# A change to a kernel

A Trainium2 kernel in raw Bass. Each change is traced through the code before it is run; then its result is given, and at the end why.

## The inputs

From the reference program:

~~~python
D_MODEL = 1024
BATCH = 1
SEQ = 256
DEPTH = 1
DEC_BATCH = 8
DEC_SEQ = 1
PAST_LEN = 2048
PAGE_SIZE = 128
A_GROUPS = ((128, 1), (512, 4), (2048, 16))
N_A_GROUPS = len(A_GROUPS)
A_HEADS = 8
A_HEAD_DIM = 64
A_ROT_DIM = A_HEAD_DIM // 4
A_BAND = 128
A_SCALE = A_HEAD_DIM ** -0.5
ROPE_THETA = 500000.0
R_HEADS = 4
R_QK_DIM = D_MODEL // R_HEADS
R_V_DIM = 2 * R_QK_DIM
R_CHUNK = 128
R_THETA = 10000.0
D_FF = ((8 * D_MODEL // 3 + 127) // 128) * 128
EPS = 1e-6
NEG = -1e30
A_QKV_W = N_A_GROUPS * A_HEADS * A_HEAD_DIM
R_QK_W = R_HEADS * R_QK_DIM
R_V_W = R_HEADS * R_V_DIM
SPLIT_SIZES = (A_QKV_W, A_QKV_W, A_QKV_W, R_QK_W, R_QK_W, R_V_W, R_V_W, D_MODEL, D_MODEL)
SPLIT_POINTS = tuple(sum(SPLIT_SIZES[:i + 1]) for i in range(len(SPLIT_SIZES) - 1))
D_IN = sum(SPLIT_SIZES)
kernel_name = 'hybrid_dilated_retention_macaron_step'
_drawn_inputs = setup_inputs
def setup_inputs(seed: int = 0) -> dict:
    key = jax.random.key(seed)
    ks = jax.random.split(key, 19)
    f32 = jnp.float32
    def nrm(k, shape, scale):
        return jax.random.normal(k, shape, f32) * scale
    def gain(k, n):
        return 1.0 + 0.05 * jax.random.normal(k, (DEPTH, n), f32)
    kv_tail = (2, A_HEADS, A_HEAD_DIM)
    return {
        'x_prompt': nrm(ks[0], (BATCH, SEQ, D_MODEL), 1.0),
        'x_sample': nrm(ks[1], (DEC_BATCH, DEC_SEQ, D_MODEL), 1.0),
        'cache_kv_a0': nrm(ks[2], (DEPTH, DEC_BATCH, min(A_GROUPS[0][0], PAST_LEN)) + kv_tail, 1.0),
        'cache_kv_a1': nrm(ks[3], (DEPTH, DEC_BATCH, min(A_GROUPS[1][0], PAST_LEN)) + kv_tail, 1.0),
        'cache_kv_a2': nrm(ks[4], (DEPTH, DEC_BATCH, min(A_GROUPS[2][0], PAST_LEN)) + kv_tail, 1.0),
        'state_ret': nrm(ks[5], (DEPTH, DEC_BATCH, R_HEADS, R_QK_DIM, R_V_DIM), 0.5),
        'ffn1_norm': gain(ks[6], D_MODEL),
        'ffn1_in': nrm(ks[7], (DEPTH, D_MODEL, 2 * D_FF), D_MODEL ** -0.5),
        'ffn1_out': nrm(ks[8], (DEPTH, D_FF, D_MODEL), D_FF ** -0.5),
        'mix_norm': gain(ks[9], D_MODEL),
        'w_in': nrm(ks[10], (DEPTH, D_MODEL, D_IN), D_MODEL ** -0.5),
        'a_q_norm': gain(ks[11], A_HEAD_DIM),
        'a_k_norm': gain(ks[12], A_HEAD_DIM),
        'w_pa': nrm(ks[13], (DEPTH, A_HEADS * A_HEAD_DIM, D_MODEL), (A_HEADS * A_HEAD_DIM) ** -0.5),
        'w_pb': nrm(ks[14], (DEPTH, R_V_W, D_MODEL), R_V_W ** -0.5),
        'w_o': nrm(ks[15], (DEPTH, D_MODEL, D_MODEL), D_MODEL ** -0.5),
        'ffn2_norm': gain(ks[16], D_MODEL),
        'ffn2_in': nrm(ks[17], (DEPTH, D_MODEL, 2 * D_FF), D_MODEL ** -0.5),
        'ffn2_out': nrm(ks[18], (DEPTH, D_FF, D_MODEL), D_FF ** -0.5),
    }
def setup_inputs(seed=0):
    import zlib
    import numpy as np
    out = dict(_drawn_inputs(seed))
    spreads = {}
    factors = {'a_q_norm': 8.0, 'ffn2_norm': 3.014}
    for name, (base, spread) in spreads.items():
        noise = np.random.default_rng([zlib.crc32(name.encode()), seed]).standard_normal(out[name].shape)
        drawn = base * np.exp(spread * noise) if base else spread * noise
        out[name] = jnp.asarray(drawn.astype(out[name].dtype))
    for name, factor in factors.items():
        out[name] = (out[name] * factor).astype(out[name].dtype)
    return out
~~~

## The kernel

This version passes the check below. Parts that the changes do not touch are left out, as marked.

~~~python
from contextlib import ExitStack
import numpy as np
import concourse.bass as bass
from concourse import mybir
F32 = mybir.dt.float32
F32R = mybir.dt.float32r
ALU = mybir.AluOpType
ACT = mybir.ActivationFunctionType
AX = mybir.AxisListType
P = 128
D = 1024
KD = D // P
S = 256
# ... lines 14 to 19 left out
G = len(GROUPS)
AH, AE = 8, 64
AW = AH * AE
AT = G * AW // P
RH, RQ, RV = 4, 256, 512
EPS = 1e-6
NEG = -1e30
SCALE = AE ** -0.5
# ... lines 28 to 37 left out
class Phase:
    def __init__(self, index):
        self.kind, self.quads, self.per_quad, self.owner = PHASES[index]
        self.q0 = sum(p[1] for p in PHASES[:index])
        self.out0 = sum(p[1] * p[2] for p in PHASES[:index] if p[3] == self.owner)
        self.previous = PHASES[index - 1][3] if index else self.owner
        self.previous_out = sum(p[1] * p[2] for p in PHASES[:index] if p[3] == self.previous)
QUADS = sum(p[1] for p in PHASES)
# ... lines 46 to 67 left out
def build_tables():
# ... lines 69 to 74 left out
    half = AE // 8
    inv = (np.float32(500000.0) ** (-np.arange(half, dtype=np.float32) / np.float32(half))).astype(np.float32)
    ang = (pos[None, :] * inv[:, None]).astype(np.float32).astype(np.float64)
    cos_a, sin_a = np.ones((P, T)), np.zeros((P, T))
    for base in (0, AE):
        for r in range(2):
            cos_a[base + r * half:base + (r + 1) * half] = np.cos(ang)
            sin_a[base + r * half:base + (r + 1) * half] = (-1.0 if r == 0 else 1.0) * np.sin(ang)
# ... lines 83 to 85 left out
    head[:AE, 2 * (AT - 1)] = 1.0
    head[AE:, 2 * (AT - 1) + 1] = 1.0
# ... lines 88 to 96 left out
    for g, (_, dil) in enumerate(GROUPS):
# ... lines 98 to 110 left out
    put("blocks", np.kron(np.eye(2), np.ones((AE, AE))))
# ... lines 112 to 125 left out
def trunk_step(nc, xT, tables, gains, w16, w11, cache0, cache1, cache2, state_in,
               yT, kT_out, v_out, ret_out, kv0_out, kv1_out, kv2_out, state_out):
    caches, kv_outs = (cache0, cache1, cache2), (kv0_out, kv1_out, kv2_out)
    with ExitStack() as ctx:
# ... lines 130 to 132 left out
            t = nc.alloc_sbuf_tensor_at(name, [P] + shape, dtype, offset=place["at"])
# ... lines 134 to 157 left out
        def at(name, offset, shape, dtype=F32):
            return nc.alloc_sbuf_tensor_at(name, [P] + shape, dtype, offset=arena + offset)
# ... lines 160 to 173 left out
        pair = at("pair", 58368, [2, 2, T])
# ... lines 175 to 179 left out
        o_ret = [at(f"o_ret{i}", a, [4, S]) for i, a in enumerate((74624, 58368))]
# ... lines 181 to 183 left out
        s_new = [at(f"s_new{i}", a, [2, RV]) for i, a in enumerate((104064, 85248))]
        state = [at(f"state{i}", a, [2 * RV]) for i, a in enumerate((0, 4096, 8192, 12288, 104064, 66816, 70912, 75008))]
        qk = at("qk", 41472, [2 * AT, T])
        v_tok = at("v_tok", 66816, [2, G * AW])
        vk_s = at("vk_s", 79104, [G * AW])
        v_s, k_s = vk_s[0:B, :], vk_s[32:32 + B, :]
        keyT = [at(f"keyT{i}", a, [AW]) for i, a in enumerate((87296, 89344, square_at - arena))]
# ... lines 191 to 201 left out
        spare = tab_at + 4 * (oa_at + 4 * T)
        obh = at("obh", 0, [RH * 4, T], F32R)
        blk = at("blk", 16896, [AT * 160])
        q_blk = blk[:, 0:AT * 144].rearrange("p (t x) -> p t x", t=AT)
        own_blk = blk[:, AT * 144:].rearrange("p (t x) -> p t x", t=AT)
        dec_p = at("dec_p", 17664, [G * P + G])
        dec_pT = at("dec_pT", 19232, [G, 64])
        dec_own = at("dec_own", 20000, [G, P])
        dec_diag = at("dec_diag", 21536, [G, P])
        dec_m = at("dec_m", 23072, [4])
        att_m = at("att_m", 24032, [2, 4])
        probT = at("probT", 16896, [2, 6 * P])
        gate_b = at("gate_b", 99584, [KD, T])
# ... lines 215 to 221 stand in the diff
        oal = at("oal", 28800, [4, T], F32R)
        merge_a = at("merge_a", 91392, [2, T])
        merge = at("merge", 93504, [2, T])
        def const(name, rows=P):
            a, b = TABLES[name]
            return tab[0:rows, a:b]
        ident, ones, blocks, head = const("ident"), const("ones"), const("blocks"), const("head")
        eps = const("eps")
        oa = tab[:, oa_at:oa_at + 4 * T].rearrange("p (n t) -> p n t", n=4)
        sel = nc.alloc_sbuf_tensor_at("sel", [P, AT * P], F32R, offset=tab_at + 4 * TABLES["cos_r"][0])
        acc = [ctx.enter_context(nc.psum_tensor(f"acc{i}", [P, 512], F32)) for i in range(2)]
        att4 = ctx.enter_context(nc.psum_tensor("att4", [P, 4, 512], F32))
        acc += [att4[:, 0], att4[:, 1]]
        aux45 = att4[:, 2:4]
        aux67 = ctx.enter_context(nc.psum_tensor("aux67", [P, 2, 512], F32))
        bank4, bank5, bank6, bank7 = aux45[:, 0], aux45[:, 1], aux67[:, 0], aux67[:, 1]
# ... lines 238 to 276 left out
        v_turned, v_out_sem, vs_out = sem("v_turned"), sem("v_tok_out"), sem("v_s_out")
# ... lines 278 to 288 left out
        dec_pe, dec_dve, dec_act, dec_v_done, v_own_done = sem("dec_pe"), sem("dec_dve"), sem("dec_act"), sem("dec_v_done"), sem("v_own_done")
        att_scores, att_masked, att_negmax = sem("att_scores"), sem("att_masked"), sem("att_negmax")
        att_exp, att_prob = sem("att_exp"), sem("att_prob")
        att_turned, att_turned_out = sem("att_turned"), sem("att_turned_out")
        att_pv, att_out = sem("att_pv"), sem("att_out")
# ... lines 294 to 301 left out
        for q in range(QUADS):
            for s in range(2):
                n = 2 * q + s
                kind = "11" if KIND_OF[q] == "fo" else "16"
                unit16[n] = (kind, sum(1 for v in unit16.values() if v[0] == kind))
# ... lines 307 to 318 left out
        def hi(act, n):
# ... lines 320 to 322 left out
            nc.scalar.activation(wh[n % HI_RING][:, 0:slot_size(n)], raw[n % RAW_RING][:, 0:slot_size(n)],
                                 ACT.Copy).then_inc(hi_done, 1)
# ... lines 325 to 357 left out
        def pe_wide_half(pe, ph, qq, j, wait_x=None, between=None):
# ... lines 359 to 364 left out
            for k in range(KD):
                if wait_x is not None:
                    wait_x(k)
                for step in (between or {}).get(k, ()):
# ... lines 369 to 393 left out
        def dve_first_sum(dve, step):
# ... lines 395 to 398 left out
            elif step == 2:
# ... lines 400 to 408 left out
        def pe_norm(pe, r):
# ... lines 410 to 412 left out
            nc.tensor.matmul(bank4[:, 0:T], ones, square_sum[:], start=True, stop=True).then_inc(sum_psum, 1)
        def act_x_hi(act, r, m):
            col = r * KD + m
            nc.scalar.activation(xh[:, m], x[:, m], ACT.Copy, scale=gain[:, col:col + 1]).then_inc(xh_done, 1)
# ... lines 417 to 421 left out
        def act_rms(act, r):
            act.wait_ge(sum_psum, r + 1)
            nc.scalar.activation(rms[:], bank4[:, 0:T], ACT.Sqrt, bias=eps, scale=1.0 / D).then_inc(rms_done, 1)
# ... lines 425 to 436 left out
        def act_normed_hi(act, k):
            act.wait_ge(normed_done, k + 1)
            nc.scalar.activation(hh[:, k], normed[:, k % 2], ACT.Copy).then_inc(normed_hi, 1)
# ... lines 440 to 507 left out
        def act_rr_quad(act, ph, qq, which):
            for j in range(4):
# ... lines 510 to 521 left out
                nc.scalar.activation(pair[:, head % 2, j % 2], acc[j][:, 0:T], ACT.Copy,
                                     scale=1.0 if which == 0 else RQ ** -0.5).then_inc(out_of["act"], 1)
        def turn_head(eng, ops, ph, head, which):
# ... lines 525 to 538 left out
            ops.tensor_tensor(turned[:, t0], pair[:, head % 2, p], cos, ALU.mult).then_inc(step, 1)
            ops.tensor_tensor(turned[:, t0 + 1], pair[:, head % 2, q_], sin, ALU.mult).then_inc(step, 1)
# ... lines 541 to 546 left out
        VKIND = {"vr": (vT_ret, 2, v_ret, vs_ret, vr_turned, vr_out, vrs_out),
                 "v": (vT, 4, v_tok, v_s, v_turned, v_out_sem, vs_out)}
        def act_v_tile(act, ph, t):
# ... lines 550 to 553 left out
            nc.scalar.activation(src[:, t % ring], acc[t % 4][:, 0:T], ACT.Copy).then_inc(out_of["act"], 1)
        def v_rows(ph, t):
            return aux45[:, t % 2, 0:S] if ph.kind == "vr" else bank5[:, 0:S]
        def v_sample_rows(ph, t):
            return aux45[0:B, t % 2, S:S + P] if ph.kind == "vr" else bank5[0:B, S:S + P]
        def act_v_small(act, ph, t):
            _, _, _, small, _, big_out, small_out = VKIND[ph.kind]
            act.wait_ge(big_out, t + 1)
            nc.scalar.activation(small[0:B, t * P:(t + 1) * P], v_sample_rows(ph, t), ACT.Copy).then_inc(small_out, 1)
# ... lines 563 to 567 left out
        def pe_v_tile(pe, ph, t):
# ... lines 569 to 574 left out
            rows = v_rows(ph, t)
            nc.tensor.transpose(rows[:, 0:P], src[:, t % ring, 0:P], ident)
            nc.tensor.transpose(rows[:, P:2 * P], src[:, t % ring, P:S], ident)
# ... lines 578 to 581 left out
        def pe_ret_a(pe, h):
# ... lines 583 to 586 left out
            for c in range(2):
                for p in range(2):
                    last = nc.tensor.transpose(bank5[:, (2 * c + p) * P:(2 * c + p + 1) * P],
                                               kr[:, 2 * h + p, c * P:(c + 1) * P], ident)
            last.then_inc(kt_psum, 1)
            for p in range(2):
                nc.tensor.matmul(bank4[:, 0:S], kr[:, 2 * h + p, 0:P], qr[:, 2 * h + p, 0:S],
                                 start=p == 0, stop=p == 1)
            for p in range(2):
                last = nc.tensor.matmul(bank4[:, S:S + P], kr[:, 2 * h + p, P:S], qr[:, 2 * h + p, P:S],
                                        start=p == 0, stop=p == 1)
            last.then_inc(a_psum, 1)
        def act_ret_k(act, h):
# ... lines 600 to 602 left out
            for c in range(2):
                col = TABLES["kdec"][0] + 2 * h + c
                nc.scalar.activation(k_dec[:, c], bank5[:, c * 2 * P:(c + 1) * 2 * P], ACT.Copy,
                                     scale=tab[:, col:col + 1]).then_inc(kdec_done, 1)
        def dve_ret_a(dve, h):
# ... lines 608 to 610 left out
            nc.vector.tensor_tensor(a_dec[:, 0:S], bank4[:, 0:S], decay(h, 0, S), ALU.mult).then_inc(adec_done, 1)
            nc.vector.tensor_tensor(a_dec[:, S:S + P], bank4[:, S:S + P], decay(h, 0, P),
# ... lines 613 to 623 left out
        def act_ret_o(act, h):
# ... lines 625 to 628 left out
            nc.scalar.activation(o_ret[h % 2][:], src, ACT.Copy)
# ... lines 630 to 635 left out
        def pe_ret_sum(pe, h):
            pe.wait_ge(osum_done, h + 1)
            pe.wait_ge(kdec_done, 2 * h + 2)
            nc.tensor.matmul(bank5[:, 0:S], ones, o_sum[:], start=True, stop=True).then_inc(oms_psum, 1)
        def act_ret_rms(act, h):
# ... lines 641 to 643 left out
            nc.scalar.activation(o_rms[:], bank5[:, 0:S], ACT.Sqrt, bias=eps, scale=1.0 / RV).then_inc(orms_done, 1)
# ... lines 645 to 665 left out
        def act_ret_state(act, h):
# ... lines 667 to 669 left out
            for p in range(2):
                nc.scalar.activation(s_new[h % 2][:, p], aux67[:, p], ACT.Copy).then_inc(snew_out, 1)
# ... lines 672 to 679 left out
        def act_qk_evac(act, ph, qq, j):
# ... lines 681 to 687 left out
            nc.scalar.activation(qk[:, t], acc[j][:, 0:T], ACT.Copy,
                                 scale=gain[:, col:col + 1]).then_inc(out_of["act"], 1)
        def qk_ms(which):
            return bank5[:, which * S:(which + 1) * S]
# ... lines 692 to 699 left out
        def act_qk_rms(act, which):
# ... lines 701 to 703 left out
            nc.scalar.activation(qk_rinv[0:32], qk_ms(which)[0:32], ACT.Sqrt, bias=eps[0:32],
                                 scale=1.0 / AE).then_inc(qk_rms_done, 1)
# ... lines 706 to 708 left out
        def act_qk_rhi(act, which):
# ... lines 710 to 712 left out
            nc.scalar.activation(qk_rhl[0:32], qk_rinv[0:32], ACT.Copy).then_inc(qk_rhi, 1)
# ... lines 714 to 717 left out
        def pe_qk_samples(pe):
            pe.wait_ge(qk_sq_s, 2 * AT)
            pe.wait_ge(qk_rms_done, 1)
            nc.tensor.matmul(bank5[:, 0:2 * AT * B], blocks, sq_s, start=True, stop=True).then_inc(qks_ms, 1)
        def act_qk_samples(act):
            act.wait_ge(qks_ms, 1)
            nc.scalar.activation(rinv_s, bank5[:, 0:2 * AT * B], ACT.Sqrt, bias=eps,
                                 scale=1.0 / AE).then_inc(qks_rms, 1)
# ... lines 726 to 749 left out
        def pe_qk_spread(pe, u):
# ... lines 751 to 753 left out
            for n in range(2):
                i = (2 * u + n) % AT
                last = nc.tensor.matmul(bank4[:, n * S:(n + 1) * S], sel[:, i * P:(i + 1) * P], qk_rhl[:], start=True, stop=True)
            last.then_inc(qk_spread, 1)
        def dve_qk_norm(dve, u):
# ... lines 759 to 761 left out
            nc.vector.tensor_tensor(two, two, bank4[:].rearrange("p (n t) -> p n t", n=2), ALU.mult).then_inc(qk_done, 1)
# ... lines 763 to 780 left out
        def act_pick(act, b):
            if b:
                act.wait_ge(vb_psum, RH * b)
            nc.scalar.activation(picked[:], pick[:, b:b + 1], ACT.Copy).then_inc(picked_done, 1)
        def pe_state_v(pe, b, h):
# ... lines 786 to 789 left out
            nc.tensor.matmul(bank6[:, :], picked[:, 0:1].to_broadcast([P, P]), vr_hl[:, h * RV:(h + 1) * RV], start=True, stop=True).then_inc(vb_psum, 1)
        def act_state(act, b, h):
# ... lines 792 to 794 left out
            nc.scalar.activation(state_of(s)[:], state_of(s)[:], ACT.Copy, scale=tab[:, g0:g0 + 1]).then_inc(state_scaled, 1)
        def dve_state(dve, b, h):
# ... lines 797 to 799 left out
            for p in range(2):
                half = state_of(s)[:, p * RV:(p + 1) * RV]
                nc.vector.scalar_tensor_tensor(half, bank6[:, :], kr_s[:, 2 * h + p, b:b + 1], half,
                                               ALU.mult, ALU.add).then_inc(state_new, 1)
        def pe_state_o(pe, b, h):
            s = 4 * b + h
            pe.wait_ge(state_new, 2 * s + 2)
            for p in range(2):
                for e in range(4):
                    last = nc.tensor.matmul(bank7[32 * e:32 * e + B, h * P:(h + 1) * P], q_own[:, 2 * h + p, b],
# ... lines 810 to 813 left out
        def act_state_rows(act):
            act.wait_ge(os_psum, B * RH)
            nc.scalar.activation(o_rows[:], bank7, ACT.Copy).then_inc(os_rows, 1)
        def pe_state_turn(pe):
            pe.wait_ge(os_rows, 1)
            for h in range(RH):
                last = nc.tensor.transpose(bank7[:, h * P:(h + 1) * P], o_rows[:, h * P:(h + 1) * P], ident)
            last.then_inc(os_turned, 1)
        def act_state_o(act):
            act.wait_ge(os_turned, 1)
            src = bank7[:].rearrange("p (h e r) -> p h e r", h=RH, e=4)[:, :, :, 0:B]
            nc.scalar.activation(o_s[:].rearrange("p (h e) b -> p h e b", e=4), src, ACT.Copy).then_inc(os_out, 1)
        def pe_samples_rows(pe, n):
            if n:
                pe.wait_ge(qks_out, n)
            for i in range(4):
                last = nc.tensor.transpose(bank6[0:B, i * P:(i + 1) * P], qk[:, AT + 4 * n + i, S:T], ident)
            last.then_inc(qks_psum, 1)
        def act_samples_rows(act, n):
            act.wait_ge(qks_psum, n + 1)
            nc.scalar.activation(k_s[:, n * AW:(n + 1) * AW], bank6[0:B], ACT.Copy).then_inc(qks_out, 1)
        def pe_scores(pe, i):
            pair, qb = i // 2, i % 2
            if i:
                pe.wait_ge(att_masked, 2 * i)
            else:
                pe.wait_ge(out_of["act"], p_gb.out0 + KD)
            keys = (qb + 1) * P
            for n in range(G):
                for r in range(2):
                    rows = slice(r * AE, (r + 1) * AE)
                    t = 4 * n + pair
                    c = (n % 2 + 1) * S
                    last = nc.tensor.matmul(att4[:, 2 * r + n // 2, c - keys:c], qk[rows, t, qb * P:(qb + 1) * P],
                                            qk[rows, AT + t, 0:keys], start=True, stop=True)
            last.then_inc(att_scores, 1)
        def att_view(t, qb):
            return t[:, :, P:2 * P] if qb == 0 else t
        def dve_scores(dve, i, r):
            qb, n = i % 2, 2 * i + r
            dve.wait_ge(att_scores, i + 1)
            if i:
                dve.wait_ge(att_turned, n - 1)
            else:
                dve.wait_ge(dec_v_done, 2 * G)
            scores = att4[:, 2 * r:2 * r + 2].rearrange("p c f -> p (c f)")[:, 0:G * S].rearrange(
                "p (g k) -> p g k", g=G)
            mask = const("mask").rearrange("p (g k) -> p g k", g=G)
            nc.vector.tensor_tensor(att_view(prob[:, r], qb), att_view(scores, qb), att_view(mask, qb), ALU.add).then_inc(att_masked, 1)
            dve.wait_ge(att_masked, n + 1)
            nc.vector.tensor_reduce(att_m[:, r, 0:1], att_view(prob[:, r], qb), AX.XY, ALU.max).then_inc(att_max, 1)
            dve.wait_ge(att_max, n + 1)
            nc.vector.tensor_scalar(att_m[:, r, 1:2], att_m[:, r, 0:1], -SCALE, None,
                                    ALU.mult).then_inc(att_negmax, 1)
# ... lines 868 to 871 left out
                                 accum_out=att_m[:, r, 2:3]).then_inc(att_exp, 1)
        def dve_sum_inverse(dve, i, r):
            dve.wait_ge(att_exp, 2 * i + r + 1)
            nc.vector.reciprocal(att_m[:, r, 3:4], att_m[:, r, 2:3]).then_inc(att_inv, 1)
        def act_prob(act, i, r):
            act.wait_ge(att_inv, 2 * i + r + 1)
            view = att_view(prob[:, r], i % 2)
            nc.scalar.activation(view, view, ACT.Copy, scale=att_m[:, r, 3:4]).then_inc(att_prob, 1)
        def att_blocks(i):
            return [(g, kb) for g in range(G) for kb in range(i % 2 + 1)]
        def turned_copies(i, r):
            return sum(1 + n % 2 for n in range(i)) * 2 + (1 + i % 2) * (r + 1)
# ... lines 884 to 893 stand in the diff
                last = nc.tensor.transpose(aux67[:, n // 4, (n % 4) * P:(n % 4 + 1) * P],
                                           prob[:, r, g, c:c + P], ident)
            last.then_inc(att_turned, 1)
        def turned_copy(eng, i, r, part):
            n = len(att_blocks(i))
            a, b = (0, min(n, 4)) if part == 0 else (4, n)
            if a >= b:
                return
            eng.wait_ge(att_turned, 2 * i + r + 1)
            if i:
                eng.wait_ge(att_pv, i)
            src = aux67[:].rearrange("p c f -> p (c f)")[:, a * P:b * P]
            if part == 0:
                nc.scalar.activation(probT[:, r, a * P:b * P], src, ACT.Copy).then_inc(att_turned_out, 1)
            else:
                nc.vector.tensor_copy(probT[:, r, a * P:b * P], src).then_inc(att_turned_out, 1)
# ... lines 910 to 926 stand in the diff
        def sp_key_load(sp, n):
            if n >= len(KEYS):
                sp.wait_ge(key_turned, n - len(KEYS) + 1)
            elif n == 4:
                sp.wait_ge(os_turned, 1)
            elif n == 5:
                sp.wait_ge(small_step, 1)
            sp.dma_start(kv[KEYS[n % len(KEYS)]][:], kv_rows(n // G, n % G, 0)).then_inc(key_in[n % len(KEYS)], 16)
        VALUES = ((0, 1, 2, 3), (8, 9, 4, 7), (5, 6, 10, 11))
        def sp_value_load(sp, n):
            group, b4 = n // 4, n % 4
            at_ = VALUES[group % 3][b4]
            if group >= 3:
                sp.wait_ge(dec_v_done, group - 2)
            elif at_ in KEYS:
                sp.wait_ge(key_turned, B * G - len(KEYS) + KEYS.index(at_) + 1)
            elif at_ == 11:
                sp.wait_ge(dec_pe, 2)
            elif group == 2:
                sp.wait_ge(key_scored, B * G)
            sp.dma_start(kv[at_][:], kv_rows(4 * (group // G) + b4, group % G, 1)).then_inc(value_in[group % 3], 16)
        def pool_blocks(pool):
# ... lines 949 to 952 left out
            for r in range(2):
                rows = slice(r * AE, (r + 1) * AE)
                q, k = (qk[rows, a:a + AT, S:T].rearrange("p t (c b) -> p t c b", c=2) for a in (0, AT))
                diagonal = q_blk[rows].rearrange("p t (c x) -> p t c x", c=2)[:, :, :, 4 * r:4 * r + 68].rearrange(
                    "p t c (b y) -> p t c b y", y=17)[:, :, :, :, 0]
                nc.gpsimd.tensor_copy(diagonal, q).then_inc(blk_done, 1)
                nc.gpsimd.tensor_tensor(own_blk[rows].rearrange("p t (c r b) -> p t c r b", c=2, r=2)[:, :, :, r], q, k,
                                        ALU.mult).then_inc(blk_done, 1)
        def key_bank(i):
            return (att4[:, 0], att4[:, 1], bank6)[i % 3]
        def pe_key_turn(pe, i):
# ... lines 964 to 967 left out
            elif i == 2:
# ... lines 969 to 974 left out
        def key_copy(eng, i):
# ... lines 976 to 978 left out
            if i % 2 == 0:
                nc.scalar.activation(keyT[i % 3][:], key_bank(i), ACT.Copy).then_inc(key_copied[0], 1)
            else:
                nc.vector.tensor_copy(keyT[i % 3][:], key_bank(i)).then_inc(key_copied[1], 1)
        def pe_score_clear(pe):
            pe.wait_ge(os_out, 1)
            some = qk[:, 0:2].rearrange("p t x -> p (t x)")[:, 0:NK]
            for n in range(4):
                nc.tensor.matmul(bank7[32 * n:32 * n + 32, 0:NK], head[:, 32:64], some, start=True, stop=False,
                                 skip_group_check=True)
        def pe_key_score(pe, i):
# ... lines 990 to 993 left out
            for n in range(4):
                last = nc.tensor.matmul(bank7[32 * n:32 * n + 16, g * P:(g + 1) * P], q_blk[:, 4 * g + n, 16 * b:16 * b + 16],
                                        keyT[i % 3][:, n * P:(n + 1) * P], start=False, stop=False, skip_group_check=True)
            last.then_inc(key_scored, 1)
        def pe_own_score(pe):
            for g in range(G):
                for n in range(4):
                    last = nc.tensor.matmul(bank7[32 * n:32 * n + 16, G * P + g:G * P + g + 1], own_blk[:, 4 * g + n],
# ... lines 1002 to 1004 left out
        def dve_dec_max(dve):
            dve.wait_ge(dec_pe, 1)
            nc.vector.tensor_reduce(dec_m[:, 0:1], bank7[:, 0:NK], AX.X, ALU.max).then_inc(dec_dve, 1)
            dve.wait_ge(dec_dve, 1)
            nc.vector.tensor_scalar(dec_m[:, 1:2], dec_m[:, 0:1], -SCALE, None, ALU.mult).then_inc(dec_dve, 1)
        def act_dec_exp(act):
            act.wait_ge(dec_dve, 2)
            nc.scalar.activation(dec_p[:], bank7[:, 0:NK], ACT.Exp, bias=dec_m[:, 1:2], scale=SCALE,
                                 accum_out=dec_m[:, 2:3]).then_inc(dec_act, 1)
        def dve_dec_prob(dve):
            dve.wait_ge(dec_act, 1)
            nc.vector.reciprocal(dec_m[:, 3:4], dec_m[:, 2:3]).then_inc(dec_dve, 1)
            dve.wait_ge(dec_dve, 3)
            nc.vector.tensor_scalar(dec_p[:], dec_p[:], dec_m[:, 3:4], None, ALU.mult).then_inc(dec_dve, 1)
            dve.wait_ge(dec_dve, 4)
            for g in range(G):
                nc.vector.tensor_scalar(dec_diag[:, g], ident, dec_p[:, G * P + g:G * P + g + 1],
                                        None, ALU.mult).then_inc(dec_dve, 1)
        def pe_dec_turn(pe):
            pe.wait_ge(dec_dve, 4)
            for g in range(G):
                nc.tensor.transpose(bank6[:, g * P:(g + 1) * P], dec_p[:, g * P:(g + 1) * P], ident)
            pe.wait_ge(dec_dve, 4 + G)
            nc.tensor.matmul(att4[0:B, 0, 0:G * P], const("rsel"), dec_diag[:].rearrange("p g r -> p (g r)"),
                             start=True, stop=True).then_inc(dec_pe, 1)
        def act_dec_turn(act):
            act.wait_ge(dec_pe, 2)
            for c in range(2):
                nc.scalar.activation(dec_pT[:, :, 32 * c:32 * c + 32].rearrange("p g (n x) -> p g n x", n=4),
                                     bank6[:, 0:G * P].rearrange("p (g n x) -> p g n x", g=G, n=4)[:, :, :, 8 * c:8 * c + 8],
                                     ACT.Copy).then_inc(dec_act, 1)
# ... lines 1036 to 1051 stand in the diff
                last = nc.tensor.matmul(aux67[32 * b4:32 * b4 + 32, half], dec_pT[:, g, 32 * half:32 * half + 32],
# ... lines 1053 to 1059 stand in the diff
                                    ALU.mult).then_inc(v_own_done, 1)
        def pe_dec_gather(pe):
# ... lines 1062 to 1068 stand in the diff
        def dve_dec_out(dve):
            dve.wait_ge(dec_pe, 3)
# ... lines 1071 to 1077 stand in the diff
        SPREAD_AT = {18 + u: u for u in range(AT // 2)}
# ... lines 1079 to 1085 stand in the diff
        block = ctx.enter_context(nc.Block())
        @block.sync
        def _(sp):
            for n in range(4):
                two = slice(2 * n, 2 * n + 2)
                sp.dma_start(x[:, two], xT[:, two]).then_inc(x_in[n], 16)
                if n == 0:
                    sp.dma_start(gain[:], gains).then_inc(gain_in, 16)
            for n in range(1, HI_RING):
                load(sp, n)
            sp.dma_start(tab[:, 0:EARLY], tables[:, 0:EARLY]).then_inc(const_in, 16)
            for n in range(HI_RING, RAW_RING):
                load(sp, n)
# ... lines 1099 to 1102 left out
            for g in (2, 1, 0):
# ... lines 1104 to 1106 left out
                for a in range(0, n, ROWS):
                    if a + ROWS < n:
                        pieces.append((dst, src, a, ROWS))
                    else:
                        pieces += [(dst, src, a, ROWS - 16), (dst, src, a + ROWS - 16, 15)]
            def roll(sp, c):
                dst, src, a, rows = pieces[c]
                sp.dma_start(dst[a:a + rows], src[a + 1:a + 1 + rows]).then_inc(rolled, 16)
# ... lines 1115 to 1176 left out
            sp.dma_start(v_out.rearrange("(c p) f -> p c f", c=2), v_tok[:]).then_inc(stored, 16)
            sp.wait_ge(rolled, 16 * len(pieces))
            sp.wait_ge(qks_out, G)
            sp.wait_ge(vs_out, AT)
            for g in range(G):
                w = caches[g].shape[1]
                sp.dma_start(kv_outs[g][:, w - 1, 0:AW], k_s[0:B, g * AW:(g + 1) * AW]).then_inc(stored, 16)
                sp.dma_start(kv_outs[g][:, w - 1, AW:2 * AW], v_s[0:B, g * AW:(g + 1) * AW]).then_inc(stored, 16)
# ... lines 1185 to 1190 left out
        def _(act):
# ... lines 1192 to 1217 left out
            for which, ph in enumerate((p_qr, p_kr)):
# ... lines 1219 to 1229 left out
            nc.scalar.activation(kr_s[:], kr[:, :, S:T], ACT.Copy)
            act.wait_ge(cleared, 2)
            act.wait_ge(vrs_out, 16)
            nc.scalar.activation(vr_hl[0:B], vs_ret[0:B], ACT.Copy).then_inc(vr_hi, 1)
            nc.scalar.activation(pick[:], const("pick"), ACT.Copy).then_inc(pick_done, 1)
# ... lines 1235 to 1248 left out
            def qk_quad(qq):
                for j in range(4):
# ... lines 1251 to 1253 left out
                    if t == AT - 2:
                        act.wait_ge(adec_done, 2 * RH)
                        nc.scalar.activation(sel[:].rearrange("p (n e) -> p n e", e=AE),
                                             const("sel").unsqueeze(2).to_broadcast([P, 2 * AT, AE]),
                                             ACT.Copy)
# ... lines 1259 to 1290 left out
            def split_ob(h):
# ... lines 1292 to 1295 left out
                nc.scalar.activation(obh[:, 4 * h:4 * h + 4], ob[:, 4 * h:4 * h + 4], ACT.Copy).then_inc(ob_hi, 1)
            for t in range(KD):
# ... lines 1298 to 1303 left out
                if t == 0:
                    act.wait_ge(small_pe, 1)
                    nc.scalar.activation(os_sum[:].rearrange("p h b -> p (h b)"), bank4[:, 0:RH * B], ACT.Sqrt,
                                         bias=eps, scale=1.0 / RV).then_inc(small_act, 1)
                if 2 <= t < 2 + RH:
                    split_ob(t - 2)
                act.wait_ge(pe_half, 4 * p_gb.q0 + t + 1)
                nc.scalar.activation(gate_b[:, t], acc[bank_of(p_gb, t)][:, 0:T], ACT.Sigmoid).then_inc(out_of["act"], 1)
            def att(u):
                i, second = divmod(u - ATT_AT, 2)
                if u < ATT_AT:
                    return
# ... lines 1316 to 1332 stand in the diff
            for i in range(16):
                if i == 0:
                    nc.scalar.activation(kr_s[:, 0, 0:1], ones[:, 0:1], ACT.Exp)
                    act_dec_exp(act)
                att(i)
                act_ahead(act, p_pb.q0 + i // 4, i % 4)
                if i == 1:
                    act_dec_turn(act)
            act.wait_ge(dec_dve, DEC_DVE)
            for t in range(KD):
                att(16 + t)
                act_ahead(act, p_ga.q0 + t // 4, t % 4)
                act.wait_ge(pe_half, 4 * p_ga.q0 + t + 1)
                nc.scalar.activation(gate_a[:, t], acc[bank_of(p_ga, t)][:, 0:T], ACT.Copy).then_inc(out_of["act"], 1)
                for n in OA_SPLIT.get(t, ()):
# ... lines 1348 to 1351 left out
            for j in range(4):
                for m in (2 * j, 2 * j + 1):
                    act.wait_ge(merge_done, m + 1)
                    nc.scalar.activation(hh[:, m], merge[:, m % 2], ACT.Copy).then_inc(merge_hi, 1)
# ... lines 1356 to 1366 left out
        def _(dve):
# ... lines 1368 to 1389 left out
            for which, ph in enumerate((p_qr, p_kr)):
# ... lines 1391 to 1464 left out
                                            os_sum[:].unsqueeze(2).to_broadcast([P, RH, 4, B]),
                                            ALU.mult).then_inc(small_step, 1)
                    dve.wait_ge(small_step, 3)
                    nc.vector.tensor_tensor(ob[:, :, S:T], ob[:, :, S:T], o_s[:], ALU.mult).then_inc(small_step, 1)
                dve_ahead(dve, p_gb.q0 + t // 4, t % 4)
            def pb_tile(m):
                dve.wait_ge(pe_half, 4 * p_pb.q0 + 2 * m + 2)
                nc.vector.tensor_tensor(gate_b[:, m], gate_b[:, m], acc[bank_of(p_pb, m)][:, 0:T],
                                        ALU.mult).then_inc(out_of["dve"], 1)
            def att(u):
                i, second = divmod(u - ATT_AT, 2)
                if u < ATT_AT:
# ... lines 1477 to 1492 stand in the diff
                if i == 1:
                    dve.wait_ge(out_of["act"], p_gb.out0 + KD)
# ... lines 1495 to 1503 stand in the diff
            for t in range(KD):
                att(16 + t)
                dve_ahead(dve, p_ga.q0 + t // 4, t % 4)
                for n in OA_SPLIT.get(t, ()):
                    dve.wait_ge(oa_hi, n + 1)
                    nc.vector.tensor_tensor(oal[:, n], oa[:, n], oah[:, n].bitcast(F32),
                                            ALU.subtract).then_inc(oa_split, 1)
            for j in range(4):
                for m in (2 * j, 2 * j + 1):
                    dve.wait_ge(pe_half, 4 * p_pa.q0 + j + 1)
                    dve.wait_ge(gate_done, m + 1)
                    nc.vector.tensor_tensor(merge_a[:, m % 2], gate_a[:, m], acc[bank_of(p_pa, m)][:, 0:T],
# ... lines 1516 to 1534 left out
        def _(pool):
# ... lines 1536 to 1543 left out
            for which, ph in enumerate((p_qr, p_kr)):
# ... lines 1545 to 1569 left out
        def _(pe):
# ... lines 1571 to 1578 left out
            for _ in range(WARM):
                nc.tensor.matmul(bank7[:, 0:2 * P], warm[:, 0], warm[:].rearrange("p n e -> p (n e)"), start=True, stop=True)
# ... lines 1581 to 1603 left out
            def slot_steps(s):
                steps = {k: [] for k in range(KD)}
                if 1 <= s <= B * RH:
                    steps[0].append(lambda: pe_state_v(pe, (s - 1) // 4, (s - 1) % 4))
                if 2 <= s <= B * RH + 1:
                    steps[1].append(lambda: pe_state_o(pe, (s - 2) // 4, (s - 2) % 4))
                if 2 <= s < 2 * AT + 2:
                    steps[6 if s == AT + 2 else 1].append(lambda: pe_qk_ms(pe, s - 2))
                if s == 2 * AT + 1:
                    steps[5].append(lambda: pe_qk_samples(pe))
                if s in SPREAD_AT:
                    steps[2].append(lambda: pe_qk_spread(pe, SPREAD_AT[s]))
                return steps
# ... lines 1617 to 1622 left out
            def qk_quad(qq):
                for j in range(4):
                    steps = slot_steps(4 * qq + j)
                    if 4 * qq + j == 1:
                        steps[0].insert(0, bank_waits)
                    pe_wide_half(pe, p_qk, qq, j, between=steps)
# ... lines 1629 to 1635 left out
            def small_sum():
                pe.wait_ge(small_step, 1)
                pe.wait_ge(qk_done, AT)
                nc.tensor.matmul(bank4[:, 0:RH * B], ones, os_sum[:].rearrange("p h b -> p (h b)"), start=True,
                                 stop=True).then_inc(small_pe, 1)
            for t in range(AT):
                steps = slot_steps(RH * p_qk.quads + t)
                if t in V_TURNED:
                    steps[1].append(lambda: v_tile(V_TURNED[t]))
                if t == AT - 1:
                    steps[1].append(lambda: pe_state_turn(pe))
                pe_wide_half(pe, p_v, t // 4, t % 4, between=steps)
            for t in range(KD):
                steps = {k: [] for k in range(KD)}
                if t < V_LAST:
                    steps[3].append(lambda: pe_v_tile(pe, p_v, AT - V_LAST + t))
                for n in range(3):
                    steps[3].append(lambda n=n: pe_key_turn(pe, 3 * t + n))
                if t == 0:
                    steps[3] += [small_sum, lambda: pe_score_clear(pe)]
                else:
                    for n in range(3):
                        steps[3].append(lambda n=n: pe_key_score(pe, 3 * t - 3 + n))
                pe_wide_half(pe, p_gb, t // 4, t % 4, between=steps)
            pe.wait_ge(ob_split, RH)
            def att_steps(u):
                steps = {k: [] for k in range(KD)}
# ... lines 1663 to 1688 stand in the diff
                pe_wait_half(pe, p_pb.q0 + i // 4, i % 4)
                if i % 2 == 0:
                    pe_wait_acc(pe, p_pb, m, 2)
                steps = att_steps(i)
                for t in range(8):
                    for step in steps[t]:
                        step()
                    k = 8 * (i % 2) + t
                    last = three_passes(acc[bank_of(p_pb, m)][:, 0:T], 4 * p_pb.q0 + i, t, obh[:, k], obl[:, k], k == 0, k == 15)
                last.then_inc(pe_half, 1)
            for t in range(KD):
                pe_wide_half(pe, p_ga, t // 4, t % 4, between=att_steps(16 + t))
            for j in range(4):
# ... lines 1702 to 1710 left out
            def k_rows(n):
                pe.wait_ge(att_out, ATT)
# ... lines 1713 to 1735 left out
def weight_units(i):
# ... lines 1737 to 1745 left out
    at = np.cumsum([0, G * AW, G * AW, G * AW, RH * RQ, RH * RQ, RH * RV, RH * RV, D, D])
# ... lines 1747 to 1759 left out
def kernel(**inputs):
# ... lines 1761 to 1768 left out
    caches = [i[f"cache_kv_a{g}"][0].reshape(B, -1, 2 * AW) for g in range(G)]
# ... lines 1770 to 1772 left out
    outs = {"yT": (P, KD, T), "kT_out": (P, AT, T), "v_out": (S, G * AW), "ret_out": (RH, RQ, RV),
# ... lines 1774 to 1781 left out
    k = r["kT_out"].transpose(2, 1, 0).reshape(T, G, AH, AE)[:S]
    v = r["v_out"].reshape(S, G, AH, AE)
    prompt = []
    for g, (window, _) in enumerate(GROUPS):
        keep = min(window, S)
        prompt.append(np.stack([k[S - keep:, g], v[S - keep:, g]], axis=1)[None, None])
    sample = [r[f"kv{g}_out"].reshape(i[f"cache_kv_a{g}"].shape) for g in range(G)]
    return (y[None, :S], y[S:, None], *prompt, r["ret_out"][None, None], *sample, r["state_out"][None])
~~~

## The check

Each version is built for the chip and then run in the instruction-level simulator with its race detector on. The run must end, and the outputs must be finite and agree with the reference within bounds. A version can fail by a data race, a semaphore race, a deadlock, NaN or inf, wrong values, a read of memory that it has not written, or a refusal by the build. The simulator fills memory that was never written with NaN and refuses most reads of bytes that still belong to an earlier tile.

## Change 1, to the kernel above

~~~diff
--- before.py
+++ after.py
@@ -215,7 +215,7 @@
         gate_a = at("gate_a", 0, [KD, T])
         kv = [at(f"kv{i}", a, [AW]) for i, a in enumerate(
             (91392, 93440, 95488, 97536, 85248, 87296, 89344, 108160, spare - arena, spare + 2048 - arena, square_at - arena, 21536))]
-        v_own = [at("v_own0", 16896, [AW]), at("v_own1", 91392, [AW])]
+        v_own = [at("v_own0", 93440, [AW]), at("v_own1", 91392, [AW])]
         prob = at("prob", 85248, [2, G, 2 * P])
         obl = at("obl", 24576, [RH * 4, T], F32R)
         oah = at("oah", 24576, [4, T], F32R)
@@ -884,10 +884,8 @@
         def pe_turn(pe, i, r):
             pe.wait_ge(att_prob, 2 * i + r + 1)
             if i == 0 and r == 0:
-                pe.wait_ge(dec_dve, DEC_DVE)
-            elif r == 0:
-                pe.wait_ge(att_out, i)
-            else:
+                pe.wait_ge(v_own_done, 1)
+            elif r:
                 pe.wait_ge(att_turned_out, turned_copies(i, 0))
             for n, (g, kb) in enumerate(att_blocks(i)):
                 c = kb * P if i % 2 else P
@@ -910,17 +908,19 @@
         def pe_pv(pe, i):
             pair = i // 2
             pe.wait_ge(att_turned_out, turned_copies(i, 1))
+            if i:
+                pe.wait_ge(att_out, i)
             blks = att_blocks(i)
             for n, (g, kb) in enumerate(blks):
                 for r in range(2):
                     c = g * AW + (2 * pair + r) * AE
-                    last = nc.tensor.matmul(bank7[r * AE:(r + 1) * AE, 256:256 + P], v_tok[:, kb, c:c + AE],
+                    last = nc.tensor.matmul(bank4[r * AE:(r + 1) * AE, 0:P], v_tok[:, kb, c:c + AE],
                                             probT[:, r, n * P:(n + 1) * P], start=n == 0, stop=n == len(blks) - 1)
             last.then_inc(att_pv, 1)
         def act_pv(act, i):
             pair, qb = i // 2, i % 2
             act.wait_ge(att_pv, i + 1)
-            nc.scalar.activation(oa[:, pair, qb * P:(qb + 1) * P], bank7[:, 256:256 + P], ACT.Copy).then_inc(att_out, 1)
+            nc.scalar.activation(oa[:, pair, qb * P:(qb + 1) * P], bank4[:, 0:P], ACT.Copy).then_inc(att_out, 1)
         def kv_rows(b, g, part):
             return caches[g][b].rearrange("(p d) c -> p d c", d=GROUPS[g][1])[:, 0, part * AW:(part + 1) * AW]
         KEYS = (0, 1, 2, 3, 4, 7)
@@ -1036,16 +1036,17 @@
             nc.scalar.activation(dec_own[0:B].rearrange("p g r -> p (g r)"), att4[0:B, 0, 0:G * P],
                                  ACT.Copy).then_inc(dec_act, 1)
         def pe_dec_own(pe):
-            pe.wait_ge(v_own_done, 1)
+            pe.wait_ge(dec_act, 4)
+            pe.wait_ge(vs_out, AT)
             for g in range(G):
                 for n in range(4):
-                    nc.tensor.matmul(bank6[:, n * 16:(n + 1) * 16],
+                    nc.tensor.matmul(bank5[:, n * 16:(n + 1) * 16],
                                      v_s[0:B, g * AW + n * P:g * AW + (n + 1) * P], dec_own[0:B, g, 32 * n:32 * n + 16],
                                      start=g == 0 and n == 0, stop=False, skip_group_check=True)
         def pe_dec_v(pe, group):
             half, g = group // G, group % G
             if group == 0:
-                pe.wait_ge(dec_act, 4)
+                pe.wait_ge(dec_act, 3)
             pe.wait_ge(value_in[group % 3], 64 * (group // 3 + 1))
             for b4 in range(4):
                 at_ = VALUES[group % 3][b4]
@@ -1053,7 +1054,7 @@
                                         kv[at_][:], start=g == 0, stop=g == G - 1)
             last.then_inc(dec_v_done, 1)
         def dve_dec_own_rows(dve, half):
-            dve.wait_ge(dec_v_done, G * (half + 1))
+            dve.wait_ge(dec_v_done, (4, 6)[half])
             nc.vector.tensor_tensor(v_own[half][:].rearrange("p (h e) -> p h e", h=AH),
                                     aux67[:, half].rearrange("p (h e) -> p h e", h=AH),
                                     const("own_head").unsqueeze(2).to_broadcast([P, AH, AE]),
@@ -1062,7 +1063,7 @@
             pe.wait_ge(v_own_done, 2)
             for half in range(2):
                 for n in range(4):
-                    out = bank6[:, n * 16 + 8 * half:n * 16 + 8 * half + 8]
+                    out = bank5[:, n * 16 + 8 * half:n * 16 + 8 * half + 8]
                     last = nc.tensor.matmul(out, v_own[half][:, n * P:(n + 1) * P], const("own_seq"),
                                             start=False, stop=half == 1 and n == 3, skip_group_check=True)
             last.then_inc(dec_pe, 1)
@@ -1071,7 +1072,7 @@
             for r in range(2):
                 rows = slice(r * AE, (r + 1) * AE)
                 nc.vector.tensor_copy(oa[rows, :, S:T].rearrange("p n (c b) -> p n c b", c=2),
-                                      bank6[rows, 0:64].rearrange("p (n c r b) -> p n c r b", n=4, c=2, r=2)[:, :, :, r]
+                                      bank5[rows, 0:64].rearrange("p (n c r b) -> p n c r b", n=4, c=2, r=2)[:, :, :, r]
                                       ).then_inc(dec_dve, 1)
         DEC_DVE = 4 + G + 2
         fi1, fo1, p_qr, p_kr, p_vr, p_gr, p_qk, p_v, p_gb, p_pb, p_ga, p_pa, p_wo, fi2, fo2 = phases
@@ -1079,7 +1080,7 @@
         SPREAD_AT.update({28 + u: AT // 2 + u for u in range(AT // 2)})
         V_TURNED = {t: t - 4 for t in range(4, AT)}
         V_LAST = 4
-        DEC_V = {2: (2, 5), 3: (3,), 4: (2, 7), 5: (5,)}
+        DEC_V = {2: (7,), 3: (4, 4), 4: (5,), 5: (5, 5)}
         ATT_AT = 5
         ATT = AH
         OA_SPLIT = {0: (0,), 1: (1,), 3: (2,), 6: (3,)}
@@ -1316,17 +1317,17 @@
                 if second:
                     if i < ATT:
                         act_exp(act, i, 1)
+                        act_prob(act, i, 1)
                     if 1 <= i <= ATT:
                         act_pv(act, i - 1)
                     if i < ATT:
-                        act_prob(act, i, 0)
-                        act_prob(act, i, 1)
                         turned_copy(act, i, 0, 0)
                 else:
                     if 1 <= i <= ATT:
                         turned_copy(act, i - 1, 1, 0)
                     if i < ATT:
                         act_exp(act, i, 0)
+                        act_prob(act, i, 0)
             def split_oa(n):
                 act.wait_ge(att_out, 2 * n + 2)
                 nc.scalar.activation(oah[:, n], oa[:, n], ACT.Copy).then_inc(oa_hi, 1)
@@ -1477,16 +1478,15 @@
                     return
                 if second:
                     if i < ATT:
-                        dve_sum_inverse(dve, i, 0)
                         dve_sum_inverse(dve, i, 1)
                         turned_copy(dve, i, 0, 1)
                 else:
-                    if i < ATT:
-                        dve_scores(dve, i, 0)
                     if 1 <= i <= ATT:
                         turned_copy(dve, i - 1, 1, 1)
                     if i < ATT:
+                        dve_scores(dve, i, 0)
                         dve_scores(dve, i, 1)
+                        dve_sum_inverse(dve, i, 0)
             for i in range(16):
                 if i == 0:
                     dve_dec_max(dve)
@@ -1495,9 +1495,9 @@
                     dve_dec_prob(dve)
                 if i in (ATT_AT, ATT_AT + 1):
                     dve_dec_own_rows(dve, i - ATT_AT)
-                if i == ATT_AT + 1:
+                att(i)
+                if i == ATT_AT + 2:
                     dve_dec_out(dve)
-                att(i)
                 if i % 2:
                     pb_tile(i // 2)
                 dve_ahead(dve, p_pb.q0 + i // 4, i % 4)
@@ -1663,26 +1663,26 @@
                 i, second = divmod(u - ATT_AT, 2)
                 if u == 0:
                     steps[1] += [lambda n=n: pe_key_score(pe, n) for n in range(B * G - 3, B * G)] + [lambda: pe_own_score(pe)]
-                if u == 1:
-                    steps[5].append(lambda: pe_dec_turn(pe))
+                if u == 2:
+                    steps[0].append(lambda: pe_dec_turn(pe))
+                for n, k in enumerate(DEC_V.get(u, ())):
+                    steps[k].append(lambda n=n: pe_dec_v(pe, sum(len(DEC_V[w]) for w in DEC_V if w < u) + n))
                 if u == ATT_AT:
                     steps[5].append(lambda: pe_dec_own(pe))
-                for n, k in enumerate(DEC_V.get(u, ())):
-                    steps[k].append(lambda n=n: pe_dec_v(pe, sum(len(DEC_V[w]) for w in DEC_V if w < u) + n))
-                if u == ATT_AT + 1:
-                    steps[5].append(lambda: pe_dec_gather(pe))
                 if u < ATT_AT:
                     return steps
                 if second:
                     if 1 <= i <= ATT:
-                        steps[0].append(lambda: pe_pv(pe, i - 1))
+                        steps[3].append(lambda: pe_pv(pe, i - 1))
                     if i < ATT:
-                        steps[7].append(lambda: pe_turn(pe, i, 0))
+                        steps[3 if i else 7].append(lambda: pe_turn(pe, i, 0))
                 else:
+                    if 1 <= i <= ATT:
+                        steps[2].append(lambda: pe_turn(pe, i - 1, 1))
                     if i < ATT:
-                        steps[1].append(lambda: pe_scores(pe, i))
-                    if 1 <= i <= ATT:
-                        steps[4].append(lambda: pe_turn(pe, i - 1, 1))
+                        steps[2].append(lambda: pe_scores(pe, i))
+                    if i == 1:
+                        steps[2].append(lambda: pe_dec_gather(pe))
                 return steps
             for i in range(16):
                 m = i // 2
~~~

### Trace

1. The diff, in order.
- `v_own0` moves from 16896 to 93440, the bytes of `kv[1]`.
- `pe_turn(0,0)` waits `v_own_done` 1 instead of `DEC_DVE`. The wait `att_out >= i` for r == 0 goes.
- `pe_pv` and `act_pv` move from `bank7[:, 256:384]` to `bank4[:, 0:P]`. `pe_pv` gains `att_out >= i`.
- `pe_dec_own` waits `dec_act` 4 and `vs_out`, and writes `bank5[:, 0:64]` instead of bank6. `pe_dec_v(0)` waits `dec_act` 3.
- `dve_dec_own_rows` waits `dec_v_done` 4 or 6. `pe_dec_gather` and `dve_dec_out` use bank5.
- `DEC_V` is respread. The ACT and DVE `att` orders change, and `dve_dec_out` moves to slot 7.
- PE slots: `pe_dec_turn` at u=2, gather at u=7 after scores, turn and pv moved.

2. Does `v_own0` at 93440..95488 clobber live values? Group 0 uses slots (0,1,2,3), and group 3 reloads them. The write on DVE waits `(4, 6)[half]`, so `dec_v_done` is 4 and group 3 has read `kv[1]`. `v_own1` in `kv[0]` waits 6. `prob` spans 85248..91392 and stays clear. Closed by the wait of 4.

3. `DEC_V` holds 1+2+1+2 = 6 groups with indices 0; 1,2; 3; 4,5. All six are issued. `dec_act` is 1 from the exp, 3 after the two `dec_pT` copies, and 4 after `dec_own`. Group 0 reads only `dec_pT`, so 3 suffices. `pe_dec_own` waits 4. Both counts agree with their producers.

4. May `probT` (16896..23040) be written while `dec_pT`, `dec_own` or `kv[11]` is still read? The first copy waits `att_turned` 1 from `pe_turn(0,0)` at u=6. On PE this lies behind groups 4 and 5 and `pe_dec_own` at u=5; the Trainium skill's TensorE page says matmuls start and complete in program order. `v_own0` no longer lies in these bytes. Closed.

5. `pe_turn(0,0)` writes three blocks in `aux67[:, 0]`, bank6. `dve_dec_own_rows(0)` reads that bank and raises `v_own_done` to 1, which the turn awaits. `pe_turn(1,0)` at u=8 also writes bank7; the gather at u=7 has waited `v_own_done` 2 by then. Closed.

6. Removed `att_out >= i`: pv no longer lies in aux67. Before `pe_turn(i,0)` at u=6+2i, k=3, `pe_pv(i-1)` stands in the same list and waits `turned_copies(i-1,1)`, so aux67 has been evacuated. For i=1 that is 2, for i=2 it is 2+4 = 6. Closed by list order.

7. Semaphore cycles in the new orders. DVE slot 5 runs scores(0,0), scores(0,1), inverse(0,0), and the last waits `att_exp` 1. ACT slot 5 runs exp(0,0), then prob(0,0), which waits `att_inv` 1. In a middle slot, u=9 (i=2), PE issues turn(1,1), then scores(2). DVE runs turned_copy(1,1,1), then scores(2,0), which waits `att_scores` 3. At u=22 the last `pe_pv(7)` waits copies that slot 21 made after turn(7,1). No cycle appears.

8. Which banks are bank4 and bank5? `aux45 = att4[:, 2:4]`, so bank4 is `att4[:, 2]` and bank5 is `att4[:, 3]`. `pe_scores` writes `att4[:, 2 * r + n // 2, c - keys:c]` with `c = (n % 2 + 1) * S`. For r=1, n=2 this is `att4[:, 3, 256-keys:256]`, inside bank5. With qb=0 the columns are 128:256; with qb=1 they are 0:256. `dve_scores(i, 1)` reads `att4[:, 2:4]` columns 0:768, including bank5 0:256.

9. Slot u=5. PE order is `pe_scores(0)` at k=2, then at k=5 `pe_dec_v` 4, `pe_dec_v` 5, `pe_dec_own`. `pe_dec_own` writes `bank5[:, 0:64]` after `dec_act` 4 and `vs_out` only. Can `dve_scores(0,1)` read bank5 at the same time? It waits `att_scores` 1 and `dec_v_done` 6. The latter fires just before `pe_dec_own`, and neither side waits on the other. Columns 128:256 are read and 0:64 written, in the same bank and quadrants. The skill's PSUM page says a TensorE write and a VectorE read of one bank and quadrant collide even at disjoint columns. This is an unordered bank conflict.

10. Slot u=7, i=1. The k=2 list is `pe_turn(0,1)`, `pe_scores(1)`, `pe_dec_gather`. `pe_scores(1)` has keys=256, so with start=True it overwrites `bank5[:, 0:256]`, the `pe_dec_own` sums in 0:64 included. Is anything evacuated first? `dve_dec_out` waits `dec_pe` 3, raised only by the gather, so no. The own part of the sample rows is lost on every schedule.

11. The gather follows with start=False onto `bank5[:, 0:64]` and adds onto scores. Its wait is `v_own_done` 2, raised in DVE slot 6, before `dve_scores(1,1)` in slot 7. That DVE instruction waits `att_scores` 2, which `pe_scores(1)` raises just before the gather. So the PE write and the DVE read touch the same bytes with no order between them. This does not depend on any ring depth: the gather sits directly behind the scores on PE.

12. bank4: `pe_pv(i-1)` at u=6+2i writes columns 0:128, which hold scores(i) for r=1 when qb=1. Its printed waits, `turned_copies(i-1,1)` and `att_out`, do not cover `dve_scores(i,1)`. `pe_wait_half` might do so through `dve_ahead`; its lines are left out, so this stays possible only. In the other direction, scores(i+1) follows `pe_turn(i,1)`, whose wait on `turned_copies(i,0)` includes an ACT copy issued after `act_pv(i-1)`. The PSUM page states strict FIFO for ScalarE, so that side is covered.

13. Weighing: the handover of `v_own0`, aux67 and probT holds. The use of bank5 does not, since it carries r=1 scores as well. Steps 9 and 11 are unordered PE-write and DVE-read pairs, the first met in slot 5. Step 10 would also give wrong values, but its effect reaches an output only at the end. With the race detector on, the forecast is a data race in bank5 as the first failure, with wrong values second.

Verdict before the run: it fails with a data race (chance of passing: 4 in 100).

### Result

The version failed with a data race.

~~~text
PsumBankConflict: PSUM bank conflict (core 0): PE WRITE(att4) and the earlier Activation READ(att4) both use PSUM bank 2, partitions 0-31, and nothing orders them: the earlier instruction is Activation instruction #656 and engine PE is only synchronized with Activation instructions through #655.
Prior Instruction I-2219 : ACT Activation out=[dt.float32@dec_own_141_set:[[384, 8], [1, 384]]] in=[dt.float32@att4_set:[[2048, 8], [1, 384]], 0, 1, 0] func=ActivationFunctionType.Copy  update:S[dec_act]++1
Current Instruction I-10808 :  PE Matmult wait:S[acc_out_act]>=76 out=[dt.float32@att4_set+128:[[2048, 128], [1, 128]]] in=[dt.float32@qk_121_set+3168:[[6336, 64], [1, 128]], dt.float32@qk_121_set:[[6336, 64], [1, 128]]] start_tensor_calc=True stop_tensor_calc=True tile_size=(64, 128) tile_position=(0, 0) 
~~~

## Trying a fix

The trace misses this fault. I-2219 is the `dec_own` copy in `act_dec_turn`; it reads `att4[0:B, 0, 0:G * P]`, PSUM bank 2, and raises `dec_act` to 4. I-10808 is the first matmul of `pe_scores(0)`, at column 128 of `att4`. Before the change `pe_dec_v(0)` awaited 4 at u=2; now it awaits 3, and `pe_dec_own` awaits 4 only at u=5, k=5, after the scores at k=2. `pe_scores(0)` needs that wait, which keeps the early `pe_dec_v`. Steps 9 to 12 remain: bank5 and bank4 hold scores. Once `v_own_done` is 2, bank7 is free until `pe_turn(1, 0)`, so own sums and gather fit there at u=7, before `pe_turn(0, 1)` lets `probT` cover `dec_own`. `pe_turn(1, 0)` must await `DEC_DVE`, and `pe_pv(i)` the masking of scores i+1.

~~~diff
--- before.py
+++ after.py
@@ -839,4 +839,5 @@
             else:
                 pe.wait_ge(out_of["act"], p_gb.out0 + KD)
+                pe.wait_ge(dec_act, 4)
             keys = (qb + 1) * P
             for n in range(G):
@@ -886,4 +887,6 @@
             if i == 0 and r == 0:
                 pe.wait_ge(v_own_done, 1)
+            elif i == 1 and r == 0:
+                pe.wait_ge(dec_dve, DEC_DVE)
             elif r:
                 pe.wait_ge(att_turned_out, turned_copies(i, 0))
@@ -909,4 +912,5 @@
             pair = i // 2
             pe.wait_ge(att_turned_out, turned_copies(i, 1))
+            pe.wait_ge(att_masked, min(2 * i + 4, 2 * ATT))
             if i:
                 pe.wait_ge(att_out, i)
@@ -1039,7 +1043,8 @@
             pe.wait_ge(dec_act, 4)
             pe.wait_ge(vs_out, AT)
+            pe.wait_ge(v_own_done, 2)
             for g in range(G):
                 for n in range(4):
-                    nc.tensor.matmul(bank5[:, n * 16:(n + 1) * 16],
+                    nc.tensor.matmul(bank7[:, n * 16:(n + 1) * 16],
                                      v_s[0:B, g * AW + n * P:g * AW + (n + 1) * P], dec_own[0:B, g, 32 * n:32 * n + 16],
                                      start=g == 0 and n == 0, stop=False, skip_group_check=True)
@@ -1064,5 +1069,5 @@
             for half in range(2):
                 for n in range(4):
-                    out = bank5[:, n * 16 + 8 * half:n * 16 + 8 * half + 8]
+                    out = bank7[:, n * 16 + 8 * half:n * 16 + 8 * half + 8]
                     last = nc.tensor.matmul(out, v_own[half][:, n * P:(n + 1) * P], const("own_seq"),
                                             start=False, stop=half == 1 and n == 3, skip_group_check=True)
@@ -1073,5 +1078,5 @@
                 rows = slice(r * AE, (r + 1) * AE)
                 nc.vector.tensor_copy(oa[rows, :, S:T].rearrange("p n (c b) -> p n c b", c=2),
-                                      bank5[rows, 0:64].rearrange("p (n c r b) -> p n c r b", n=4, c=2, r=2)[:, :, :, r]
+                                      bank7[rows, 0:64].rearrange("p (n c r b) -> p n c r b", n=4, c=2, r=2)[:, :, :, r]
                                       ).then_inc(dec_dve, 1)
         DEC_DVE = 4 + G + 2
@@ -1668,6 +1673,6 @@
                 for n, k in enumerate(DEC_V.get(u, ())):
                     steps[k].append(lambda n=n: pe_dec_v(pe, sum(len(DEC_V[w]) for w in DEC_V if w < u) + n))
-                if u == ATT_AT:
-                    steps[5].append(lambda: pe_dec_own(pe))
+                if u == ATT_AT + 2:
+                    steps[2].append(lambda: pe_dec_own(pe))
                 if u < ATT_AT:
                     return steps
~~~

The score write now follows the `dec_own` read. For i=0 the turns fill three blocks, all in bank6, so bank7 keeps its sums and written-bits between own and gather. Each DVE score read of bank4 precedes the pv write. The added waits name work of earlier slots, or for `pe_dec_own` DVE slot 6 against PE slot 7, so no cycle is visible. The left-out rings and `act_exp` lines are the remaining risk. Chance of passing: 84 in 100.

The patched version passed the check.

The run confirms that the whole patch passes; no hunk was tested alone, and the patched version was not run on a chip. The patch cures the reported fault with a real order. It gives up the own sums' early place: they move from slot 5 to slot 7 and follow `v_own_done` 2, and `pe_turn(1, 0)` now follows `dve_dec_out`. `pe_dec_v(0)` keeps its lower wait, `dec_act` 3, and `pe_pv` keeps `bank4`. The step of `pe_dec_v(0)` is not early in the slot: change 1 had moved it from k=2 to k=7 of u=2.

## Why change 1 failed

The rule comes from the message and from the Trainium skill's PSUM page: a TensorE write and a ScalarE read of one bank and quadrant can collide unless something orders them. The old wait for `dec_act` 4 in `pe_dec_v` protected every later PE matmul in queue order. A chip would be harmed if the two overlap in time, by an error and a corrupted `dec_own`; not run.

The trace in hindsight. The outcome was reached by a wrong cause: steps 9, 11 and 13 blame bank5, while the message names PSUM bank 2, `att4[:, 0]`.

Step 3 is incomplete: "so 3 suffices" holds for group 0 itself, but not for the kernel. The wait for 4 also held back `pe_scores(0)`. Step 13 is false: "a data race in bank5 as the first failure". The reported pair comes earlier in PE's slot 5, at k=2. Step 8 overstates the read for even i: with qb=0 `att_view` takes only the upper 128 columns of each group's 256, so bank5 is read in 128:256, as step 9 has it.

The code supports the bank5 conflicts of steps 9 and 11 and the overwrite of step 10, but no run shows them. The patched version moves these sums to `bank7[:, 0:64]`. Step 12's possible bank4 race rested on left-out lines. The result does not settle it; the patched version adds an `att_masked` wait to `pe_pv`.

To carry over. When a change lowers a semaphore wait or moves it later on an in-order engine, list every later instruction of that engine that relied on it, not only the reader beside it. Check what those instructions touch, by bank and quadrant in PSUM and by bytes in SBUF, against the accesses the old count covered.
